# A change to a kernel

A Trainium2 kernel in raw Bass. Each change is traced through the code before it is run; then its result is given, and at the end why.

## The inputs

From the reference program:

~~~python
D_MODEL = 1024
BATCH = 1
SEQ = 256
DEPTH = 2
D_FF = 2816
RET_HEADS = 4
RET_QK_DIM = 128
RET_V_DIM = 128
RET_CHUNK = 128
MLA_HEADS = 8
MLA_NOPE = 64
MLA_ROPE = 32
MLA_V = 64
Q_LORA = 256
KV_LORA = 128
Q_BLOCK = 128
ROPE_THETA = 10000.0
EPS = 1e-6
RET_Q_W = RET_HEADS * RET_QK_DIM
RET_V_W = RET_HEADS * RET_V_DIM
IN_SPLITS = [RET_Q_W, RET_Q_W, RET_V_W, RET_V_W, Q_LORA, KV_LORA, MLA_ROPE]
IN_WIDTH = sum(IN_SPLITS)
IN_OFFSETS = list(np.cumsum(IN_SPLITS)[:-1])
MIX_WIDTH = RET_HEADS * RET_V_DIM + MLA_HEADS * MLA_V
DEPTH_2 = 1
GRID_W = 64
ATTN_HEADS = 8
ATTN_KV_HEADS = 2
GQA_GROUP = ATTN_HEADS // ATTN_KV_HEADS
HEAD_DIM = 64
ROPE_AXIS_DIM = HEAD_DIM // 2
HGRN_HEADS = 4
HGRN_DK = 128
HGRN_DV = 128
HGRN_CHUNK = 32
HGRN_SCALE = HGRN_DK ** -0.5
N_GROUPS = 4
EXPERTS_PER_GROUP = 8
N_EXPERTS = N_GROUPS * EXPERTS_PER_GROUP
TOP_K = 2
D_EXPERT = 512
ATTN_Q_W = ATTN_HEADS * HEAD_DIM
ATTN_KV_W = ATTN_KV_HEADS * HEAD_DIM
HGRN_K_W = HGRN_HEADS * HGRN_DK
def setup_inputs(seed=0):
    out = dict(first_inputs(seed))
    for name, value in second_inputs(seed + 1).items():
        if name != "x":
            out[name + "_2"] = value
    return out
def setup_inputs(seed=0):
    import zlib
    import numpy as np
    out = dict(_drawn_inputs(seed))
    spreads = {}
    factors = {'ret_head_norm': 3.318,
     'q_lat_norm': 7.483,
     'kv_lat_norm': 6.282,
     'qn_nope': 5.081,
     'qn_rope': 8.0,
     'kn_nope': 8.0,
     'kn_rope': 8.0,
     'g_mix_2': 3.902,
     'q_norm_2': 8.0,
     'k_norm_2': 8.0,
     'hgrn_norm_2': 18.97,
     'lb_fwd_2': 3.49,
     'lb_bwd_2': 3.903,
     'b_router_group_2': 30.456,
     'b_router_expert_2': 64.0,
     'g_ffn_2': 8.0,
     'w_router_group_2': 3.465,
     'w_router_expert_2': 3.402,
     'w_exp_gate_2': 3.228,
     'w_exp_up_2': 3.019,
     'w_exp_down_2': 3.013}
    for name, (base, spread) in spreads.items():
        noise = np.random.default_rng([zlib.crc32(name.encode()), seed]).standard_normal(out[name].shape)
        drawn = base * np.exp(spread * noise) if base else spread * noise
        out[name] = __import__('jax').numpy.asarray(drawn.astype(out[name].dtype))
    for name, factor in factors.items():
        out[name] = (out[name] * factor).astype(out[name].dtype)
    return out
~~~

## The kernel

This version passes the check below. Parts that the changes do not touch are left out, as marked.

~~~python
import math
from contextlib import ExitStack
import numpy as np
import concourse.bass as bass
from concourse import mybir
ACT = mybir.ActivationFunctionType
ALU = mybir.AluOpType
F32 = mybir.dt.float32
F32R = mybir.dt.float32r
I32 = mybir.dt.int32
AX = mybir.AxisListType.X
P = 128
D = 1024
S = 256
T = S // P
KC = D // P
# ... lines 17 to 21 left out
HALF = 1024
# ... lines 23 to 25 left out
RH, RD = 4, 128
# ... lines 27 to 31 left out
AH, AKV, AD = 8, 2, 64
GH, GD, GC = 4, 128, 32
# ... lines 34 to 36 left out
NG, EG, NE, FE = 4, 8, 32, 512
BS = 32
Q = P // BS
MAXB = 2 * S // BS + NE
FK = FE // P
LOGITS = NG + NE
RING = 3
def constants():
    lg = np.log(1.0 - 2.0 ** (-5.0 - np.arange(RH, dtype=np.float64)))
    m, c = np.arange(P)[:, None, None], np.arange(S)[None, None, :]
    rel = (c - m).astype(np.float64)
# ... lines 48 to 56 left out
    same = np.arange(P)[:, None] // GC == np.arange(P)[None, :] // GC
    later = np.arange(P)[None, :] >= np.arange(P)[:, None]
    reach = np.stack([same & later, same & later.T], axis=1).astype(np.int32)
    carry = np.broadcast_to((np.arange(HALF) % GC != 0).astype(np.float32), (P, HALF))
    p, k = np.arange(P)[:, None], np.arange(MAXB + 1)[None, :]
    slots = p % BS + BS * k
    ids = np.arange(NE)[None, :]
# ... lines 64 to 71 stand in the diff
TWO_PI = (6.28125, 1.9350051879882812e-3, 3.019916050561733e-7)
PI_BELOW = 3.1415925
def program(nc, a, out, stages):
    with ExitStack() as ctx:
        def sb(name, shape, dt=F32):
            return ctx.enter_context(nc.sbuf_tensor(name, shape, dt))
        def sem(name):
            return ctx.enter_context(nc.semaphore(name))
        base = (nc.sbuf_base + 31) // 32 * 32
        KB = 1024
        def at(name, shape, kb, dt=F32):
            return nc.alloc_sbuf_tensor_at(name, shape, dt, offset=base + int(kb * KB))
# ... lines 84 to 87 left out
        xn = at("xn", [P, T, D], 104)
        hhi = at("hhi", [P, KC, S], 112, F32R)
        hlo = at("hlo", [P, KC, S], 120, F32R)
        gain = at("gain", [P, D], 128)
# ... lines 92 to 153 left out
        gate = [at(f"gate{c}", [P, T, 512], 132 + 4 * c) for c in range(4)]
# ... lines 155 to 162 left out
        sin_m = at("sin_m", [P, T, ROPE // 2], 199.125)
        g_ret = at("g_ret", [P, RH * RD], 199.25)
        g_lat = at("g_lat", [P, LAT], 201.25)
# ... lines 166 to 172 stand in the diff
        both = at("both", [P, T, NE], 122)
        place = at("place", [P, T, 2, NE], 122.25)
        e8 = at("e8", [P, T, NE], 122.75)
        g4 = at("g4", [P, T, 6, NG], 123)
        x8 = at("x8", [P, T, 6, EG], 123.25)
        blocks = at("blocks", [P, 3, NE], 123.75)
        over = at("over", [P, NE, S // BS - 1], 125)
# ... lines 180 to 202 stand in the diff
        freq = at("freq", [P, NF], 144)
        sums = at("sums", [P, 2, MH, T], 205.25)
        bank = [ctx.enter_context(nc.psum_tensor(f"bank{i}", [P, 512], F32)) for i in range(8)]
        Y = bank[0:4]
        GU = bank[4:6]
# ... lines 208 to 217 left out
        xn_ready = sem("xn_ready")
# ... lines 219 to 226 left out
        y_ready = sem("y_ready")
# ... lines 228 to 312 left out
        route_loaded = sem("route_loaded")
# ... lines 314 to 321 left out
        rows_done = sem("rows_done")
        rows_ready = sem("rows_ready")
# ... lines 324 to 344 stand in the diff
        b0, m0 = 0, SLOTS - 1
        moe = stages[-1][0] == "moe"
# ... lines 347 to 428 left out
        def _(sp):
            sp.dma_start(x[:], a["x"][0].rearrange("(t p) d -> p t d", p=P)).then_inc(x_loaded, 16)
            sp.dma_start(ident[:], a["ident"]).then_inc(x_loaded, 16)
            def load_constants():
                sp.dma_start(pos_i[:], a["positions"]).then_inc(consts_loaded, 16)
                sp.dma_start(freq[:], a["freq"]).then_inc(consts_loaded, 16)
                sp.dma_start(decay[:], a["decay"]).then_inc(consts_loaded, 16)
                sp.dma_start(causal[:], a["causal"]).then_inc(consts_loaded, 16)
            def ffn_batch(i, par, cols, wait):
                _, l, n = plan[i][0]
                wg, wu, wd = (a[f"ffn{n}_w_{w}"] for w in ("gate", "up", "down"))
                for j in range(3):
                    if wait is not None:
                        sp.wait_ge(lo_ready, wait[j])
                    if j < 2:
                        src = (wg, wu)[j][l, :, bass.ds(cols * 2 * P, 2 * P)].rearrange("(k p) f -> p k f", p=P)
                        dst = raw[:, par, j, :].rearrange("p (k f) -> p k f", f=2 * P)
                    else:
                        src = wd[l, bass.ds(cols * 2 * P, 2 * P), :].rearrange("(h p) n -> p h n", p=P)
                        dst = raw[:, par, j, :].rearrange("p (h n) -> p h n", n=D)
                    sp.dma_start(dst, src).then_inc(raw_landed[par][j], 16)
            def mid_batch(i, k, wait):
                par = (plan[i][1] + k) % 2
                for j in range(3):
                    if wait is not None:
                        sp.wait_ge(lo_ready, wait[j])
                    src, n = (mid_jobs(plan[i][0][1]) if plan[i][0][0] == "mid" else mix2_jobs())[3 * k + j]
                    dst = raw[:, par, j, 0:2 * n]
                    if len(src.shape) == 3:
                        dst = dst.rearrange("p (k n) -> p k n", n=src.shape[2])
                    sp.dma_start(dst, src).then_inc(raw_landed[par][j], 16)
            for i, (st, b, m) in enumerate(plan):
                before = [None if i == 0 else last_use(i - 1, batches(i - 1) - 2 + k) for k in range(2)]
                if st[0] == "ffn":
# ... lines 463 to 467 left out
                    with sp.Fori(0, 4) as r:
                        for k in range(2):
                            ffn_batch(i, (b + 3 + k) % 2, r * 2 + (3 + k), [w + r * 12 for w in last_use(i, k + 1)])
                else:
                    for k in range(batches(i)):
                        mid_batch(i, k, before[k] if k < 2 else last_use(i, k - 2))
# ... lines 474 to 486 stand in the diff
                    for k in range(2):
                        for w in last_use(last, batches(last) - 2 + k):
                            sp.wait_ge(lo_ready, w)
                expert(0, 0, None)
                sp.wait_ge(tr_ready, 4 * columns_index(last) + 12)
                expert(2, 2, None)
                sp.wait_ge(x_ready, 4 * last + 4)
                expert(1, 1, None)
                sp.wait_ge(cum_ready, 1)
# ... lines 496 to 501 left out
            sp.wait_ge(x_ready, 4 * len(stages))
            sp.dma_start(out[0].rearrange("(t p) d -> p t d", p=P), x[:]).then_inc(stored, 16)
            sp.wait_ge(stored, 16)
        @block.gpsimd
        def _(gp):
            last_mid = None
            for i, (st, b, m) in enumerate(plan):
                name = {"ffn": f"ffn{st[-1]}_norm", "mid": "mix_norm", "mix2": "g_mix_2"}[st[0]]
                if i:
                    gp.wait_ge(xn_ready, 2 * i)
                gp.dma_start(gain[:], a[name][layer(st):layer(st) + 1, :].broadcast_to([P, D])).then_inc(gain_loaded, 16)
                if st[0] == "mix2":
                    gp.wait_ge(xn_ready, 2 * i + 2)
                    for dst, src in [(axial[:], a["axial"]), (lb_in[:], a["lb_cols"]),
                                     (g_hn[:], a["hgrn_norm_2"][0:1, :].broadcast_to([P, GD]))]:
                        gp.dma_start(dst, src).then_inc(m2_loaded, 16)
                    gp.wait_ge(tr_ready, 4 * columns_index(i) + 4)
                    for dst, src in [(carry[:], a["carry"]), (reach[:], a["reach"])]:
                        gp.dma_start(dst, src).then_inc(late_loaded, 16)
# ... lines 521 to 523 left out
                    for e, src in enumerate((a["q_norm_2"], a["k_norm_2"])):
                        gp.dma_start(g_64[:, e, :], src[0:1, :].broadcast_to([P, AD])).then_inc(late_loaded, 16)
                if st[0] == "mid":
# ... lines 527 to 535 left out
                    ]:
                        gp.dma_start(dst, src.broadcast_to([P, dst.shape[1]])).then_inc(mgain_loaded, 16)
            if moe:
                i = len(plan)
                gp.wait_ge(aqk_ready, 2)
# ... lines 541 to 548 stand in the diff
                ]:
                    gp.dma_start(dst, src).then_inc(route_loaded, 16)
        @block.scalar
        def _(act):
            def split_hi(st, par, value, job, half, m, slot, inc=1):
# ... lines 554 to 556 left out
                src = landed_view(par, st, job, half)
                nc.scalar.activation(slot_view(whi, slot, src), src, ACT.Copy).then_inc(hi_ready, inc)
            def columns(n):
                for g in range(4):
                    t, h = g // 2, g % 2
                    act.wait_ge(tr_ready, 4 * n + g + 1)
                    nc.scalar.activation(hhi[:, 4 * h:4 * h + 4, t * P:(t + 1) * P],
                                         TR[g][:].rearrange("p (k c) -> p k c", c=P),
                                         ACT.Copy).then_inc(hhi_ready, 1)
# ... lines 566 to 569 left out
            def ffn(i):
                st, b, m = plan[i]
                base = 22 * kind_index(i)
                def window(c, o, r, last=False):
# ... lines 574 to 576 left out
                    nc.scalar.activation(th[:, o % 2, :], GU[o % 2][:, 0:S], ACT.Tanh, scale=0.5).then_inc(th_ready, 1)
                    split_hi(st, (b + k) % 2, batch_value(b + k, r), 2, o % 2, m + 3 * c, m + 3 * o, 3 if tail else 1)
                    act.wait_ge(actf_ready, base + c + 1)
                    nc.scalar.activation(act_hi[:, o % 2, :], act_f[:, o % 2, :], ACT.Copy).then_inc(acthi_ready, 1)
# ... lines 581 to 603 left out
            def mixer(i):
# ... lines 605 to 609 left out
                for t in range(T):
                    nc.scalar.activation(b4[:, t, :], bank[t][:, 0:CB], ACT.Copy).then_inc(b4_ready, 1)
# ... lines 612 to 614 left out
                for t in range(T):
                    act.wait_ge(lattr_ready, 2 * z + t + 1)
                    nc.scalar.activation(lat_hi[:, :, t * P:(t + 1) * P],
                                         bank[6 + t][:, 0:LAT].rearrange("p (k c) -> p k c", c=P),
                                         ACT.Copy).then_inc(lathi_ready, 1)
# ... lines 620 to 671 left out
            def mixer2(i):
# ... lines 673 to 679 left out
                def factors(d):
# ... lines 681 to 686 left out
                    last = GC - 1 if d == 0 else 0
# ... lines 688 to 717 left out
                for t in range(T):
                    nc.scalar.activation(g_v[:, t, :], bank[4 + t][:], ACT.Copy).then_inc(v2_ready, 1)
                splits(21)
                product(9)
                for t in range(T):
                    nc.scalar.activation(aqkv[:, t, 0:512], bank[6 + t][:], ACT.Copy).then_inc(aq2_ready, 1)
# ... lines 724 to 727 left out
                for t in range(T):
                    nc.scalar.activation(aqkv[:, t, 512:768], bank[4 + t][:, 0:S], ACT.Copy).then_inc(aq2_ready, 1)
# ... lines 730 to 732 left out
                for t in range(T):
                    nc.scalar.activation(g_g[:, t, :], bank[6 + t][:], ACT.Tanh, scale=0.5).then_inc(hgth_ready, 1)
# ... lines 735 to 749 left out
                for g in range(6):
# ... lines 751 to 753 left out
                    dst = aT_q[0:AD, 4 * e:4 * e + 4, t * P:(t + 1) * P] if e < 2 else aT_k[0:AD, :, t * P:(t + 1) * P]
                    nc.scalar.activation(dst, bank[2 + g % 4][0:AD, 0:n * P].rearrange("p (h c) -> p h c", c=P),
                                         ACT.Copy).then_inc(aT_ready, 1)
# ... lines 757 to 780 left out
            def experts(i):
                n = columns_index(i)
                for g in range(4):
                    t, h = g // 2, g % 2
                    act.wait_ge(tr_ready, 4 * n + g + 1)
                    nc.scalar.activation(hcol[:, 4 * h:4 * h + 4, t * P:(t + 1) * P],
                                         TR[g][:].rearrange("p (k c) -> p k c", c=P), ACT.Copy).then_inc(hhi_ready, 1)
# ... lines 788 to 790 left out
                nc.scalar.activation(x8[:, :, 1, :], x8[:, :, 0, :], ACT.Exp).then_inc(eexp_ready, 1)
                act.wait_ge(rows_done, 1)
# ... lines 793 to 813 stand in the diff
                nc.scalar.activation(turns[:], ang[:], ACT.Sin, scale=0.5).then_inc(sines_ready, 1)
                for (s_, n0, n1) in ((sin_r, 0, RD // 2), (sin_m, RD // 2, NF)):
                    nc.scalar.activation(s_[:], ang[:, :, n0:n1], ACT.Sin).then_inc(sines_ready, 1)
                nc.scalar.preload_act_table(ACT.Tanh)
            nc.scalar.preload_act_table(ACT.Tanh)
            for i, (st, b, m) in enumerate(plan):
# ... lines 820 to 830 left out
        def _(dve):
            steps = [0]
            def link(*ins):
                for step in ins:
                    steps[0] += 1
                    step.then_inc(dve_step, 1)
                dve.wait_ge(dve_step, steps[0])
            def split_lo(st, par, job, half, m, slot, inc=1):
                dve.wait_ge(hi_ready, m + 1)
                src = landed_view(par, st, job, half)
                nc.vector.tensor_tensor(slot_view(wlo, slot, src), src,
                                        slot_view(whi, slot, src).bitcast(F32), ALU.subtract).then_inc(lo_ready, inc)
# ... lines 843 to 856 left out
            def columns(n):
                for g in range(4):
                    t, h = g // 2, g % 2
                    dve.wait_ge(hhi_ready, 4 * n + g + 1)
                    nc.vector.tensor_tensor(hlo[:, 4 * h:4 * h + 4, t * P:(t + 1) * P],
                                            TR[g][:].rearrange("p (k c) -> p k c", c=P),
                                            hhi[:, 4 * h:4 * h + 4, t * P:(t + 1) * P].bitcast(F32),
                                            ALU.subtract).then_inc(hlo_ready, 1)
            def update_x(i, scale):
                dve.wait_ge(y_ready, i + 1)
# ... lines 867 to 871 left out
            def ffn(i):
                st, b, m = plan[i]
                base = 22 * kind_index(i)
                def window(c, o, last=False):
# ... lines 876 to 885 left out
                    nc.vector.tensor_tensor(act_lo[:, o % 2, :], act_f[:, o % 2, :],
                                            act_hi[:, o % 2, :].bitcast(F32), ALU.subtract).then_inc(actlo_ready, 1)
# ... lines 888 to 913 left out
            def mixer(i):
# ... lines 915 to 917 left out
                def rope(t, o, src, ready):
                    c = cos_r[:, t:t + 1, :].broadcast_to([P, 2 * RH, RD // 2])
                    s_ = sin_r[:, t:t + 1, :].broadcast_to([P, 2 * RH, RD // 2])
                    xx = src.rearrange("p (g d) -> p g d", d=RD // 2)
# ... lines 922 to 1049 left out
            def mixer2(i):
# ... lines 1051 to 1072 left out
                def log_sums(d):
# ... lines 1074 to 1079 left out
                    mid, last = (GC // 2, GC - 1) if d == 0 else (GC // 2 - 1, 0)
                    nc.vector.tensor_tensor(chunks(g_t), chunks(g_b), column(g_b, mid), ALU.subtract).then_inc(t2_ready, 1)
                    nc.vector.tensor_tensor(chunks(g_ee[d]), column(g_b, last), chunks(g_b), ALU.subtract).then_inc(t2_ready, 1)
                def weigh(d):
# ... lines 1084 to 1087 left out
                    for n, (h0, h1) in enumerate(halves(d)):
                        to = chunks(g_kh1)[:, :, h0:h1]
# ... lines 1090 to 1096 left out
                def states(d):
                    dve.wait_ge(dec2_ready, d + 1)
                    for s_ in range(NCH - 1):
# ... lines 1100 to 1106 left out
                        src = bank[4 + k % 2]
# ... lines 1108 to 1212 left out
                for t in range(T):
                    nc.vector.tensor_tensor(yy[:, t, 0:512].rearrange("p (h d) -> p h d", d=AD),
                                            bank[t][:].rearrange("p (h d) -> p h d", d=AD),
                                            sums[:, 1, :, t:t + 1].broadcast_to([P, AH, AD]), ALU.mult).then_inc(ya_ready, 1)
# ... lines 1217 to 1223 left out
                for c in range(2):
                    product(24 + c)
                    link(*[nc.vector.scalar_tensor_tensor(h_sq[:, t, :], gate[2 + c][:, t, :], 1.0,
                                                          bank[4 + 2 * c + t][:], ALU.add, ALU.mult) for t in range(T)])
                    for t in range(T):
                        w = merged[:, t, c * 512:(c + 1) * 512]
                        nc.vector.tensor_tensor(w, w, h_sq[:, t, :], ALU.add).then_inc(merged_ready, 1)
                    dve.wait_ge(merged_ready, 2 * c + 2)
# ... lines 1232 to 1249 stand in the diff
                first_slot = route[:, c:c + MAXB + 1]
                c += MAXB + 1
                slot_of = route[:, c:c + MAXB + 1]
                c += MAXB + 1
                limits = route[:, c:c + S // BS - 1]
                c += S // BS - 1
                iota = route[:, c:c + NE]
                V = nc.vector
                def value(j, t=slice(0, T)):
                    return one[:, t, j:j + 1]
                def first_of(hit, tmp, width, o):
                    ids = low[:, 0:width].rearrange("p (o w) -> p o w", o=1).broadcast_to([P, T, width])
# ... lines 1262 to 1268 stand in the diff
                gl = logits[:, :, 0:NG]
                link(V.tensor_reduce(value(0), gl, AX, ALU.max))
                V.tensor_tensor(g4[:, :, 0, :], gl, value(0).broadcast_to([P, T, NG]), ALU.subtract).then_inc(glogits_ready, 1)
# ... lines 1272 to 1287 left out
                V.tensor_tensor(x8[:, :, 0, :], x8[:, :, 5, :], value(4).broadcast_to([P, T, EG]),
                                ALU.subtract).then_inc(elogits_ready, 1)
# ... lines 1290 to 1316 left out
                V.tensor_copy(cum[:, 1:NE + 1], blocks[:, 1, :]).then_inc(cum_ready, 1)
                link(V.tensor_tensor(blocks[:, 0, :], blocks[:, 1, :], blocks[:, 0, :], ALU.subtract))
                dve.wait_ge(cum_ready, 1)
                link(*[V.scalar_tensor_tensor(e8[:, t, :], blocks[:, 0, :], float(BS), bank[5][:, t * NE:(t + 1) * NE],
                                              ALU.mult, ALU.add) for t in range(T)])
                link(*[V.tensor_tensor(place[:, t, e, :], pick[:, t, e, :], e8[:, t, :], ALU.mult) for t in range(T) for e in range(2)])
                link(*[V.tensor_reduce(one[:, t, 2:4], place[:, t, :, :], AX, ALU.add) for t in range(T)])
                for v, col in enumerate((2, 3, 10, 11)):
# ... lines 1325 to 1362 stand in the diff
                pf = small[:, 0, 0:T]
                link(nc.vector.tensor_copy(pf, pos_i[:]))
# ... lines 1365 to 1375 left out
            for i, (st, b, m) in enumerate(plan):
                norm_rows(i)
                if i == 0:
                    first_splits(0)
                columns(columns_index(i))
                if i == 0:
# ... lines 1382 to 1388 stand in the diff
        @block.tensor
        def _(pe):
            def three(o, sh, sl, mh, ml, first, last):
                nc.tensor.matmul(o, sh, mh, start=first, stop=False)
# ... lines 1393 to 1404 left out
            def ffn(i):
                st, b, m = plan[i]
                base = 22 * kind_index(i)
                def gate_up(o, mg, mu, sg_, su_, used=1):
                    for e, (mm, slot) in enumerate([(mg, sg_), (mu, su_)]):
# ... lines 1410 to 1415 left out
                        ins.then_inc(split_used, used if e else 1)
                def down(c, o, mm, slot, first, last, used=1):
# ... lines 1418 to 1425 left out
                    if last:
                        ins.then_inc(y_ready, 1)
                    else:
                        ins.then_inc(split_used, used)
# ... lines 1430 to 1442 left out
            def mixer(i):
                st, b, m = plan[i]
                z = kind_index(i)
                def use(ins, job, half):
                    last = (job, half) == (3 * batches(i) - 1, 1)
                    ins.then_inc(y_ready if last else split_used, 2 if (job, half) == (1, 0) else 1)
# ... lines 1449 to 1519 left out
                for g in range(8):
# ... lines 1521 to 1524 left out
                    src = (q, kf)[o]
# ... lines 1526 to 1555 left out
            def mixer2(i):
                st, b, m = plan[i]
                def use(ins, job, half):
                    last = (job, half) == (3 * batches(i) - 1, 1)
# ... lines 1560 to 1701 left out
            def experts(i):
                for t in range(T):
                    pe.wait_ge(xn_ready, 2 * i + t + 1)
                    for h in range(2):
                        for k in range(4):
                            ins = nc.tensor.transpose(TR[2 * t + h][:, k * P:(k + 1) * P],
# ... lines 1708 to 1730 stand in the diff
                nc.tensor.matmul(bank[5][:, NE:2 * NE], before, both[:, 1, :], start=False, stop=True)
                nc.tensor.matmul(bank[5][:, 2 * NE:3 * NE], ones, both[:, 0, :], start=True, stop=False)
                nc.tensor.matmul(bank[5][:, 2 * NE:3 * NE], ones, both[:, 1, :], start=False, stop=True).then_inc(counts_done, 1)
                pe.wait_ge(diag_ready, 1)
                for h in range(2):
                    ins = nc.tensor.matmul(bank[6 + h][:], ones, diag[:, 4 * h:4 * h + 4, :].rearrange("p v c -> p (v c)"),
# ... lines 1737 to 1778 stand in the diff
                    with pe.Fori(lo, hi) as k:
                        block_of(k, j, (round_ + 1) * 16)
                pe.wait_ge(cum_ready, 1)
                with pe.Fori(0, NE // RING) as r:
                    for j in range(RING):
                        expert(r * RING + j, j, r)
                for e in range(NE // RING * RING, NE):
# ... lines 1786 to 1793 stand in the diff
                columns(columns_index(i), xn, xn_ready, [2 * i + t + 1 for t in range(T)])
                {"ffn": ffn, "mid": mixer, "mix2": mixer2}[st[0]](i)
            if moe:
                experts(len(plan))
STAGES = [st for l in range(DEPTH) for st in (("ffn", l, 1), ("mid", l), ("ffn", l, 2))] + [("mix2",), ("moe",)]
# ... lines 1799 to 1808 stand in the diff
    out = nc.dram_tensor("out", (1, S, D), F32, kind="ExternalOutput").ap()
    program(nc, aps, out, STAGES)
    r = run_bass_kernel_spmd(nc, [{f"in_{k}": v for k, v in arrays.items()}], core_ids=[0])
    return r.results[0]["out"]
~~~

## The check

Each version is built for the chip and then run in the instruction-level simulator with its race detector on. The run must end, and the outputs must be finite and agree with the reference within bounds. A version can fail by a data race, a semaphore race, a deadlock, NaN or inf, wrong values, a read of memory that it has not written, or a refusal by the build. The simulator fills memory that was never written with NaN and refuses most reads of bytes that still belong to an earlier tile.

## Change 1, to the kernel above

~~~diff
--- before.py
+++ after.py
@@ -64,8 +64,7 @@
     parts = [ids - 64, BS * k, slots, BS * np.arange(1, S // BS)[None, :], ids]
     route = np.concatenate([np.broadcast_to(w, (P, w.shape[1])) for w in parts], axis=1).astype(np.float32)
     before = np.triu(np.ones((P, P)), 1)
-    stack = p % BS == np.arange(BS)[None, :]
-    square = np.concatenate([before, np.ones((P, P)), stack], axis=1).astype(np.float32)
+    square = np.concatenate([before, np.ones((P, P))], axis=1).astype(np.float32)
     return {"route": np.ascontiguousarray(route), "square": square, "axial": np.ascontiguousarray(axial.astype(np.float32)), "reach": reach, "carry": np.ascontiguousarray(carry),
             "ident": np.eye(P, dtype=np.float32), "decay": decay.astype(np.float32),
             "causal": mask.astype(np.float32), "freq": np.ascontiguousarray(freq)}
@@ -166,7 +165,8 @@
         g_q = at("g_q", [P, QD], 202.75)
         g_k = at("g_k", [P, QD], 203.125)
         small = at("small", [P, 6, 64], 203.5)
-        expert_w = [[at(f"expert_w{e}{w}", [P, 4 * HALF], kb + 16 * w) for w in range(3)] for e, kb in enumerate((0, 48, 142))]
+        expert_gu = [at(f"expert_gu{e}", [P, KC, Q, 2 * P], kb) for e, kb in enumerate((0, 48, 142))]
+        expert_dn = [at(f"expert_dn{e}", [P, FK, D], kb + 32) for e, kb in enumerate((0, 48, 142))]
         hcol = at("hcol", [P, KC, S], 112)
         logits = at("logits", [P, T, LOGITS], 120)
         pick = at("pick", [P, T, 2, NE], 121)
@@ -180,23 +180,22 @@
         cum = at("cum", [P, NE + 1], 124.25, I32)
         one = at("one", [P, T, 12], 124.5)
         diag = at("diag", [P, 8, P], 126)
-        gu_sb = at("gu_sb", [P, 2, FE], 132)
-        y_sb = at("y_sb", [P, D], 136)
+        y_sb = at("y_sb", [P, D // Q], 136)
         h_e = at("h_e", [P, KC, BS], 140)
-        e_th = at("e_th", [P, FK, BS], 141)
-        e_sg = at("e_sg", [P, FK, BS], 141.5)
-        e_hid = at("e_hid", [P, FK, BS], 190)
-        take = at("take", [P, T, BS], 190.5)
-        take2 = at("take2", [P, T, BS], 190.75)
-        w_router = at("w_router", [P, KC, NE], 200)
-        w_group = at("w_group", [P, KC, NG], 201)
+        e_th = at("e_th", [P, FE // Q], 141)
+        e_sg = at("e_sg", [P, FE // Q], 141.5)
+        e_hid = at("e_hid", [P, FE // Q], 190)
+        e_hidT = at("e_hidT", [P, FK, BS], 190.5)
+        take = at("take", [P, T, BS], 132)
+        hits = at("hits", [P, 2 * T, BS], 132.5)
+        w_router = at("w_router", [P, KC, LOGITS], 200)
         b_router = at("b_router", [P, LOGITS], 201.25)
         route = at("route", [P, 2 * NE + 2 * (MAXB + 1) + S // BS - 1], 192.5)
-        square = at("square", [P, 2 * P + BS], 193.5)
+        square = at("square", [P, 2 * P], 193.5)
         rows4 = at("rows4", [P, 4, S], 194.75)
         give = at("give", [P, S], 198.75)
         give2 = at("give2", [P, S], 191)
-        rel = at("rel", [P, T, 2, MAXB + 1], 202.25)
+        rel = at("rel", [P, 2 * T, MAXB + 1], 202.25)
         pos_i = at("pos_i", [P, T], 205, I32)
         ang = at("ang", [P, T, NF], 142)
         turns = at("turns", [P, T, NF], 143)
@@ -324,21 +323,20 @@
         cum_ready = sem("cum_ready")
         gu_landed = [sem(f"gu_landed{e}") for e in range(RING)]
         down_landed = [sem(f"down_landed{e}") for e in range(RING)]
-        acc_open = sem("acc_open")
         take_step = sem("take_step")
         take_ready = sem("take_ready")
         gathered = sem("gathered")
         he_ready = sem("he_ready")
         gu_done = sem("gu_done")
-        gu_copied = sem("gu_copied")
-        turned = sem("turned")
         eth_ready = sem("eth_ready")
         esg_ready = sem("esg_ready")
+        hid_step = sem("hid_step")
         ehid_ready = sem("ehid_ready")
         ydown_done = sem("ydown_done")
         y_copied = sem("y_copied")
         give_step = sem("give_step")
         give_ready = sem("give_ready")
+        half_given = sem("half_given")
         given = sem("given")
         OPEN = 1
         plan = []
@@ -474,13 +472,16 @@
                         if i == k == 0:
                             load_constants()
             def expert(e, j, used):
-                for w, name in enumerate(("gate", "up", "down")):
-                    src = a[f"w_exp_{name}_2"][0, bass.ds(e, 1)].rearrange("e (p k) n -> p (e k n)", p=P)
-                    if w == 0 and used is not None:
-                        sp.wait_ge(gu_done, used * 2)
-                    if w == 2 and used is not None:
-                        sp.wait_ge(ydown_done, used * 2)
-                    sp.dma_start(expert_w[j][w][:], src).then_inc(gu_landed[j] if w < 2 else down_landed[j], 16)
+                if used is not None:
+                    sp.wait_ge(gu_done, used)
+                for h in range(2):
+                    src = a["exp_gu"][bass.ds(e, 1), :, h * 4096:(h + 1) * 4096].rearrange("e p n -> p (e n)")
+                    dst = expert_gu[j][:, 4 * h:4 * h + 4, :, :].rearrange("p k q n -> p (k q n)")
+                    sp.dma_start(dst, src).then_inc(gu_landed[j], 16)
+                if used is not None:
+                    sp.wait_ge(ydown_done, used)
+                src = a["exp_dn"][bass.ds(e, 1), :, :].rearrange("e p n -> p (e n)")
+                sp.dma_start(expert_dn[j][:].rearrange("p k n -> p (k n)"), src).then_inc(down_landed[j], 16)
             if moe:
                 last = len(plan) - 1
                 if plan:
@@ -541,8 +542,7 @@
                 gp.dma_start(gain[:], a["g_ffn_2"][0:1, :].broadcast_to([P, D])).then_inc(gain_loaded, 16)
                 gp.wait_ge(ya_ready, 2)
                 for dst, src in [
-                    (w_group[:], a["w_router_group_2"][0].rearrange("(p k) n -> p k n", p=P)),
-                    (w_router[:], a["w_router_expert_2"][0].rearrange("(p k) n -> p k n", p=P)),
+                    (w_router[:], a["router"]),
                     (b_router[:, 0:NG], a["b_router_group_2"][0:1, :].broadcast_to([P, NG])),
                     (b_router[:, NG:], a["b_router_expert_2"][0:1, :].broadcast_to([P, NE])),
                     (route[:], a["route"]), (square[:], a["square"]),
@@ -793,21 +793,13 @@
                 for h in range(2):
                     nc.scalar.activation(rows4[:, 2 * h:2 * h + 2, :].rearrange("p v c -> p (v c)"), bank[6 + h][:],
                                          ACT.Copy).then_inc(rows_ready, 1)
-                act.wait_ge(gathered, 1)
-                nc.scalar.activation(h_e[:].rearrange("p k s -> p (k s)"), bank[6][:, 0:KC * BS], ACT.Copy).then_inc(he_ready, 1)
                 act.wait_ge(cum_ready, 1)
                 total = act.value_load(cum[0:1, NE:NE + 1], min_val=NE, max_val=MAXB)
                 with act.Fori(0, total) as k:
-                    act.wait_ge(gu_done, k * 2 + 1)
-                    nc.scalar.activation(gu_sb[:, 0, :], GU[0][:], ACT.Copy).then_inc(gu_copied, 1)
-                    act.wait_ge(turned, k + 1)
-                    nc.scalar.activation(e_th[:].rearrange("p c s -> p (c s)"), bank[7][:, 0:FK * BS], ACT.Tanh,
-                                         scale=0.5).then_inc(eth_ready, 1)
-                    act.wait_ge(gathered, k + 2)
-                    nc.scalar.activation(h_e[:].rearrange("p k s -> p (k s)"), bank[6][:, 0:KC * BS],
-                                         ACT.Copy).then_inc(he_ready, 1)
-                    act.wait_ge(ydown_done, k * 2 + 1)
-                    nc.scalar.activation(y_sb[:, 0:512], GU[0][:], ACT.Copy).then_inc(y_copied, 1)
+                    act.wait_ge(gu_done, k + 1)
+                    nc.scalar.activation(e_th[:], bank[4][:, 0:P], ACT.Tanh, scale=0.5).then_inc(eth_ready, 1)
+                    act.wait_ge(ydown_done, k + 1)
+                    nc.scalar.activation(y_sb[:], bank[5][:, 0:D // Q], ACT.Copy).then_inc(y_copied, 1)
             def sines():
                 nc.scalar.preload_act_table(ACT.Sin)
                 act.wait_ge(angles_ready, 1)
@@ -1232,18 +1224,15 @@
                 columns(columns_index(i) + 2)
                 splits(59)
                 update_x(i, 0.5)
-            def norm_rows(i, permuted=False):
+            def norm_rows(i):
                 dve.wait_ge(squares_ready, 2 * i + 2)
                 link(mean_eps(0, T, D))
                 r = small[:, 3, 0:T]
                 rsqrt(T, r)
                 dve.wait_ge(gain_loaded, 16 * (i + 1))
                 for t in range(T):
-                    to, xx, gg_ = xn[:, t, :], x[:, t, :], gain[:]
-                    if permuted:
-                        to = to.rearrange("p (k c) -> p c k", k=KC)
-                        xx, gg_ = (w.rearrange("p (c k) -> p c k", k=KC) for w in (xx, gg_))
-                    nc.vector.scalar_tensor_tensor(to, xx, r[:, t:t + 1], gg_, ALU.mult, ALU.mult).then_inc(xn_ready, 1)
+                    nc.vector.scalar_tensor_tensor(xn[:, t, :], x[:, t, :], r[:, t:t + 1], gain[:],
+                                                   ALU.mult, ALU.mult).then_inc(xn_ready, 1)
             def experts(i):
                 low = route[:, 0:NE]
                 c = NE
@@ -1262,7 +1251,7 @@
                     link(V.tensor_tensor(tmp, hit, ids, ALU.mult))
                     link(V.tensor_reduce(value(o), tmp, AX, ALU.min))
                     link(V.tensor_tensor(hit, ids, value(o).broadcast_to([P, T, width]), ALU.is_equal))
-                dve.wait_ge(route_loaded, 96)
+                dve.wait_ge(route_loaded, 80)
                 dve.wait_ge(logits_done, 1)
                 link(V.tensor_tensor(logits[:], bank[4][:, 0:T * LOGITS].rearrange("p (t n) -> p t n", t=T),
                                      b_router[:].rearrange("p (o n) -> p o n", o=1).broadcast_to([P, T, LOGITS]), ALU.add))
@@ -1325,38 +1314,36 @@
                     for t in range(T):
                         ins = V.tensor_scalar(diag[:, 2 * v + t, :], ident[:], one[:, t, col:col + 1], None, ALU.mult)
                 ins.then_inc(diag_ready, 1)
-                link(*[V.tensor_tensor(rel[:, t, e, :], one[:, t, 2 + e:3 + e].broadcast_to([P, MAXB + 1]), first_slot, ALU.subtract)
+                link(*[V.tensor_tensor(rel[:, 2 * t + e, :], one[:, t, 2 + e:3 + e].broadcast_to([P, MAXB + 1]), first_slot, ALU.subtract)
                        for t in range(T) for e in range(2)])
-                def tokens_to_slots(k, kk, value_):
-                    for t in range(T):
-                        V.tensor_scalar(take[:, t, :], iota, rel[:, t, 0, kk], None, ALU.is_equal)
-                        ins = V.tensor_scalar(take2[:, t, :], iota, rel[:, t, 1, kk], None, ALU.is_equal)
-                    ins.then_inc(take_step, 1)
+                def tokens_to_slots(kk, value_):
+                    V.tensor_tensor(hits[:], iota.rearrange("p (o s) -> p o s", o=1).broadcast_to([P, 2 * T, BS]),
+                                    rel[:, :, kk].broadcast_to([P, 2 * T, BS]), ALU.is_equal).then_inc(take_step, 1)
                     dve.wait_ge(take_step, value_)
-                    V.tensor_tensor(take[:], take[:], take2[:], ALU.add).then_inc(take_ready, 1)
-                tokens_to_slots(0, slice(0, 1), 1)
-                dve.wait_ge(acc_open, 1)
+                    by_token = hits[:].rearrange("p (t e) s -> p t e s", e=2)
+                    V.tensor_tensor(take[:], by_token[:, :, 0, :], by_token[:, :, 1, :], ALU.add).then_inc(take_ready, 1)
+                def slots_to_columns(value_):
+                    dve.wait_ge(gathered, value_)
+                    V.transpose(h_e[:].rearrange("p k s -> p (k s)"), bank[6][:, 0:D // Q]).then_inc(he_ready, 1)
+                tokens_to_slots(slice(0, 1), 1)
+                slots_to_columns(1)
                 dve.wait_ge(rows_ready, 2)
                 total = dve.value_load(cum[0:1, NE:NE + 1], min_val=NE, max_val=MAXB)
                 with dve.Fori(0, total) as k:
-                    dve.wait_ge(gathered, k + 1)
-                    tokens_to_slots(k + 1, bass.ds(k + 1, 1), k + 2)
-                    dve.wait_ge(gu_done, k * 2 + 2)
-                    V.tensor_copy(gu_sb[:, 1, :], GU[1][:]).then_inc(gu_copied, 1)
+                    tokens_to_slots(bass.ds(k + 1, 1), k + 2)
+                    dve.wait_ge(eth_ready, k + 1)
+                    V.scalar_tensor_tensor(e_sg[:], e_th[:], 1.0, bank[4][:, 0:P], ALU.add, ALU.mult).then_inc(esg_ready, 1)
+                    dve.wait_ge(esg_ready, k + 1)
+                    V.tensor_tensor(e_hid[:], e_sg[:], bank[4][:, P:2 * P], ALU.mult).then_inc(hid_step, 1)
+                    dve.wait_ge(hid_step, k + 1)
+                    V.transpose(e_hidT[:].rearrange("p k s -> p (k s)"), e_hid[:]).then_inc(ehid_ready, 1)
+                    slots_to_columns(k + 2)
                     dve.wait_ge(given, k + 1)
                     V.scalar_tensor_tensor(give[:], rows4[:, 0, :], slot_of[:, bass.ds(k, 1)], rows4[:, 2, :], ALU.is_equal, ALU.mult)
                     V.scalar_tensor_tensor(give2[:], rows4[:, 1, :], slot_of[:, bass.ds(k, 1)], rows4[:, 3, :],
                                            ALU.is_equal, ALU.mult).then_inc(give_step, 1)
                     dve.wait_ge(give_step, k + 1)
                     V.tensor_tensor(give[:], give[:], give2[:], ALU.add).then_inc(give_ready, 1)
-                    dve.wait_ge(eth_ready, k + 1)
-                    V.scalar_tensor_tensor(e_sg[:].rearrange("p c s -> p (c s)"), e_th[:].rearrange("p c s -> p (c s)"), 1.0,
-                                           bank[7][:, 0:FK * BS], ALU.add, ALU.mult).then_inc(esg_ready, 1)
-                    dve.wait_ge(esg_ready, k + 1)
-                    V.tensor_tensor(e_hid[:].rearrange("p c s -> p (c s)"), e_sg[:].rearrange("p c s -> p (c s)"),
-                                    bank[7][:, FK * BS:2 * FK * BS], ALU.mult).then_inc(ehid_ready, 1)
-                    dve.wait_ge(ydown_done, k * 2 + 2)
-                    V.tensor_copy(y_sb[:, 512:D], GU[1][:]).then_inc(y_copied, 1)
                 update_x(i, 1.0)
             def angles():
                 dve.wait_ge(consts_loaded, 64)
@@ -1382,7 +1369,7 @@
                     angles()
                 {"ffn": ffn, "mid": mixer, "mix2": mixer2}[st[0]](i)
             if moe:
-                norm_rows(len(plan), permuted=True)
+                norm_rows(len(plan))
                 nc.vector.memset(give[:], 0.0).then_inc(give_ready, 1)
                 nc.vector.memset(y_sb[:], 0.0).then_inc(y_copied, 1)
                 experts(len(plan))
@@ -1708,23 +1695,24 @@
                                                       xn[:, t, (4 * h + k) * P:(4 * h + k + 1) * P], ident[:])
                         ins.then_inc(tr_ready, 1)
                 pe.wait_ge(hhi_ready, 4 * columns_index(i) + 4)
-                pe.wait_ge(route_loaded, 96)
-                for t in range(T):
-                    for w, c0, c1 in ((w_group, 0, NG), (w_router, NG, LOGITS)):
-                        for k in range(KC):
-                            ins = nc.tensor.matmul(bank[4][:, t * LOGITS + c0:t * LOGITS + c1], hcol[:, k, t * P:(t + 1) * P],
-                                                   w[:, k, :], start=k == 0, stop=k == KC - 1)
+                pe.wait_ge(route_loaded, 80)
+                for t in range(T):
+                    for k in range(KC):
+                        ins = nc.tensor.matmul(bank[4][:, t * LOGITS:(t + 1) * LOGITS], hcol[:, k, t * P:(t + 1) * P],
+                                               w_router[:, k, :], start=k == 0, stop=k == KC - 1)
                 ins.then_inc(logits_done, 1)
                 pe.wait_ge(give_ready, 1)
                 pe.wait_ge(y_copied, 1)
-                def scatter(first, last):
-                    for t in range(T):
-                        for h in range(2):
-                            ins = nc.tensor.matmul(Y[2 * t + h][:], give[:, t * P:(t + 1) * P], y_sb[:, h * 512:(h + 1) * 512],
-                                                   start=first, stop=last, skip_group_check=True)
+                for c in range(4):
+                    nc.tensor.matmul(Y[c][:, 0:2], give[:, 0:P], give[:, 0:2], start=True, stop=False, skip_group_check=True)
+                def scatter(part, last):
+                    for t, q_ in (((0, 0), (0, 2), (1, 1), (1, 3)), ((0, 1), (0, 3), (1, 0), (1, 2)))[part]:
+                        rows_ = slice(BS * q_, BS * (q_ + 1))
+                        ins = nc.tensor.matmul(Y[2 * t + q_ // 2][:, (q_ % 2) * S:(q_ % 2 + 1) * S], give[rows_, t * P:(t + 1) * P],
+                                               y_sb[rows_, :], start=False, stop=last, tile_position=(BS * q_, 0),
+                                               skip_group_check=True)
                     return ins
-                scatter(True, False).then_inc(acc_open, 1)
-                before, ones, stack = square[:, 0:P], square[:, P:2 * P], square[:, 2 * P:]
+                before, ones = square[:, 0:P], square[:, P:2 * P]
                 pe.wait_ge(picks_ready, 1)
                 nc.tensor.matmul(bank[5][:, 0:NE], before, both[:, 0, :], start=True, stop=True)
                 nc.tensor.matmul(bank[5][:, NE:2 * NE], ones, both[:, 0, :], start=True, stop=False)
@@ -1737,42 +1725,38 @@
                                            start=True, stop=True)
                 ins.then_inc(rows_done, 1)
                 def gather():
-                    for k in range(KC):
-                        for t in range(T):
-                            ins = nc.tensor.matmul(bank[6][:, k * BS:(k + 1) * BS], xn[:, t, k * P:(k + 1) * P], take[:, t, :],
-                                                   start=t == 0, stop=t == 1)
+                    for t in range(T):
+                        for q_ in range(Q):
+                            ins = nc.tensor.matmul(bank[6][BS * q_:BS * (q_ + 1), 0:D // Q], take[:, t, :],
+                                                   xn[:, t, q_ * (D // Q):(q_ + 1) * (D // Q)], start=t == 0, stop=t == 1,
+                                                   tile_position=(0, BS * q_))
                     ins.then_inc(gathered, 1)
                 pe.wait_ge(take_ready, 1)
                 pe.wait_ge(rows_ready, 2)
                 gather()
                 def block_of(k, j, landed):
-                    wg, wu, wd = (expert_w[j][w][:].rearrange("p (k n) -> p k n", k=n) for w, n in enumerate((KC, KC, FK)))
                     pe.wait_ge(gu_landed[j], landed * 2)
                     pe.wait_ge(he_ready, k + 1)
-                    pe.wait_ge(y_copied, k * 2 + 1)
-                    for o, w in enumerate((wg, wu)):
-                        for c in range(KC):
-                            q_ = c % Q
-                            ins = nc.tensor.matmul(GU[o][BS * q_:BS * (q_ + 1), :], h_e[:, c, :], w[:, c, :], start=c < Q, stop=c >= Q,
-                                                   tile_position=(0, BS * q_))
-                        ins.then_inc(gu_done, 1)
+                    for c in range(KC):
+                        for q_ in range(Q):
+                            ins = nc.tensor.matmul(bank[4][BS * q_:BS * (q_ + 1), 0:2 * P], h_e[:, c, :], expert_gu[j][:, c, q_, :],
+                                                   start=c == 0, stop=c == KC - 1, tile_position=(0, BS * q_))
+                    ins.then_inc(gu_done, 1)
                     pe.wait_ge(give_ready, k + 1)
-                    scatter(False, False).then_inc(given, 1)
-                    pe.wait_ge(gu_copied, k * 2 + 2)
-                    for o in range(2):
-                        for c in range(FK):
-                            lhs = gu_sb[:, o, :].rearrange("p (m c) -> p c m", c=FK)[:, c, :]
-                            ins = nc.tensor.matmul(bank[7][:, (FK * o + c) * BS:(FK * o + c + 1) * BS], lhs, stack, start=True, stop=True)
-                    ins.then_inc(turned, 1)
+                    pe.wait_ge(y_copied, k + 1)
+                    scatter(0, False).then_inc(half_given, 1)
                     pe.wait_ge(take_ready, k + 2)
                     gather()
+                    pe.wait_ge(half_given, k + 1)
+                    scatter(1, False).then_inc(given, 1)
                     pe.wait_ge(down_landed[j], landed)
                     pe.wait_ge(ehid_ready, k + 1)
-                    for h in range(2):
-                        for c in range(FK):
-                            ins = nc.tensor.matmul(GU[h][BS * c:BS * (c + 1), :], e_hid[:, c, :], wd[:, c, h * 512:(h + 1) * 512],
-                                                   start=True, stop=True, tile_position=(0, BS * c))
-                        ins.then_inc(ydown_done, 1)
+                    for c in range(FK):
+                        for q_ in range(Q):
+                            ins = nc.tensor.matmul(bank[5][BS * q_:BS * (q_ + 1), 0:D // Q], e_hidT[:, c, :],
+                                                   expert_dn[j][:, c, q_ * (D // Q):(q_ + 1) * (D // Q)],
+                                                   start=c == 0, stop=c == FK - 1, tile_position=(0, BS * q_))
+                    ins.then_inc(ydown_done, 1)
                 def expert(e, j, round_):
                     lo = pe.value_load(cum[0:1, bass.ds(e, 1)], min_val=0, max_val=MAXB)
                     hi = pe.value_load(cum[0:1, bass.ds(e + 1, 1)], min_val=1, max_val=MAXB)
@@ -1786,8 +1770,10 @@
                     expert(e, e % RING, e // RING)
                 total = pe.value_load(cum[0:1, NE:NE + 1], min_val=NE, max_val=MAXB)
                 pe.wait_ge(give_ready, total + 1)
-                pe.wait_ge(y_copied, total * 2 + 1)
-                scatter(False, True).then_inc(y_ready, 1)
+                pe.wait_ge(y_copied, total + 1)
+                scatter(0, False).then_inc(half_given, 1)
+                pe.wait_ge(half_given, total + 1)
+                scatter(1, True).then_inc(y_ready, 1)
             pe.wait_ge(x_loaded, 32)
             nc.tensor.transpose(bank[0][:, 0:P], ident[:], ident[:]).then_inc(split_used, OPEN)
             for i, (st, b, m) in enumerate(plan):
@@ -1799,10 +1785,17 @@
 def kernel(**inputs):
     import concourse.bacc as bacc
     from concourse.bass_utils import run_bass_kernel_spmd
-    arrays = {k: np.ascontiguousarray(v) for k, v in inputs.items() if not k.startswith("lb_")}
+    packed = ("w_exp_gate_2", "w_exp_up_2", "w_exp_down_2", "w_router_group_2", "w_router_expert_2")
+    arrays = {k: np.ascontiguousarray(v) for k, v in inputs.items() if not k.startswith("lb_") and k not in packed}
     arrays["positions"] = np.ascontiguousarray(np.asarray(inputs["positions"])[0].reshape(T, P).T)
     bounds = np.stack([np.asarray(inputs["lb_fwd_2"]), np.asarray(inputs["lb_bwd_2"])])
     arrays["lb_cols"] = np.ascontiguousarray(bounds.reshape(2, 2, GH, GD).transpose(3, 0, 1, 2))
+    gate, up, down, group, expert = (np.asarray(inputs[k])[0] for k in packed)
+    gu = np.stack([w.reshape(NE, Q, KC, BS, Q, P).transpose(0, 1, 3, 2, 4, 5) for w in (gate, up)], axis=5)
+    arrays["exp_gu"] = np.ascontiguousarray(gu.reshape(NE, P, 2 * KC * FE))
+    arrays["exp_dn"] = np.ascontiguousarray(down.reshape(NE, Q, FK, BS, D).transpose(0, 1, 3, 2, 4).reshape(NE, P, FK * D))
+    router = np.concatenate([group, expert], axis=1)
+    arrays["router"] = np.ascontiguousarray(router.reshape(KC, P, LOGITS).transpose(1, 0, 2))
     arrays.update(constants())
     nc = bacc.Bacc("TRN2", target_bir_lowering=False, num_devices=1)
     aps = {k: nc.dram_tensor(f"in_{k}", v.shape, mybir.dt.from_np(v.dtype), kind="ExternalInput").ap() for k, v in arrays.items()}
~~~

### Trace

1. The hunks in order.
- `constants`: `square` loses `stack`, leaving [128, 256].
- Allocation: `expert_gu` at 0/48/142 KiB and `expert_dn` 32 KiB above each; `y_sb` is [P, 256]; `e_hidT`, `hits` and `take` move; `w_router` is [P, 8, 36]; `rel` becomes [P, 4, 49].
- Semaphores: `acc_open`, `gu_copied` and `turned` go; `hid_step` and `half_given` come.
- SP: expert loads from `exp_gu` and `exp_dn`, reuse counts halved.
- GpSimd: one router DMA instead of two.
- ACT: loop cut to a tanh and one copy from bank 5; the `h_e` copies go.
- DVE: `norm_rows` loses `permuted`; `hits`, two `V.transpose`; the route wait becomes 80.
- PE: router, opening matmuls, two-part `scatter`, `gather`, `block_of`, tail.
- Host: weights packed.

2. Space. `expert_gu` is 8·4·256·4 = 32768 bytes, `expert_dn` 4·1024·4 = 16384, so each set fills 48 KiB: 0–48, 48–96, 142–190, as before. `e_hid` is 190–190.5, `e_hidT` 190.5–191, `give2` 191–192. `take` is 132–132.25, `hits` 132.5–133, `y_sb` 136–137, `h_e` 140–141, `e_th` and `e_sg` fill 141–142. `w_router` takes 1152 bytes, 200–201.125, below `b_router` at 201.25. `take` now lies over `gate[0]`; its first write follows `logits_done` and the route loads, after the mixer's work. No overlap among live tiles shows.

3. Route count. The list has `w_router`, two `b_router` slices, `route`, `square`: 5·16 = 80. Both printed waits say 80.

4. Does the router still meet the right rows? `xn` is now in natural order, so `hcol[p, k]` is feature 128k+p. The host's `router.reshape(KC, P, LOGITS).transpose(1, 0, 2)` gives [p, k] = row 128k+p, group columns first. Agreement. Bank 4's second token group starts with `start=True`; by the Trainium skill's PSUM page that clears bits, not data, so the first group's logits stay.

5. Gather layout. `bank[6][32q+s, j]` is slot s, feature 256q+j. `V.transpose` works in independent 32×32 blocks (the VectorE page), so `h_e[32q+i, c, s]` is feature 256q+32c+i. The host splits D as (Q, KC, BS) and moves it to (Q, BS) on partitions, KC next: the same index. Columns follow as (Q', 2, P), matching `[P, KC, Q, 2 * P]`; stacking on axis 5 puts gate before up.

6. Gate/up. `bank[4][32q'+s, 0:128]` is gate for F = 128q'+f, columns 128:256 are up. `e_hid[32q'+s, f]` transposes to `e_hidT[32q'+i, c, s]` with F = 128q'+32c+i. `down.reshape(NE, Q, FK, BS, D).transpose(0, 1, 3, 2, 4)` has that index. The result in bank 5 at 32q+s is output columns 256q..256q+255. Each DVE op there has at most one PSUM input. For `start=c == 0` per quadrant, the cleared zero region is only that quadrant, so the four interleaved groups do not erase each other.

7. Scatter. Part 0 is (0,0)→Y[0], (0,2)→Y[1], (1,1)→Y[2], (1,3)→Y[3]; part 1 is (0,1)→Y[0], (0,3)→Y[1], (1,0)→Y[2], (1,2)→Y[3]. Columns `(q_ % 2) * S` place feature 256q correctly. `slot_of` repeats p%32+32k in each quadrant, so every 32-row band of `give` is the full slot set.
Could two row tiles write one bank together? Within a part the banks differ. Between parts PE waits `half_given` at k+1. From part 1 of k to part 0 of k+1, PE waits `give_ready` k+2, which DVE raises only after `given` k+1. Closed.

8. The opening writes only columns 0:2 with `start=True`. Is the rest of the bank stale? The bits of the whole bank are cleared over all four quadrants, so the first `start=False` scatter overwrites columns not yet written, and the first two accumulate onto 0 from the zeroed `give`. Block 0's scatter covers all 512 columns over its two parts. The opening is a full-height tile, and the first row tile comes after `he_ready` 1, which rests on a later `gathered`; PE matmuls complete in order. Part 0's final matmuls carry no stop, which the PSUM page calls without effect; `skip_group_check` is set.

9. Loop counts, k=0. DVE before the loop: take_step 1, take_ready 1; PE gathers → gathered 1; DVE → he_ready 1. PE: gu_done 1; give_ready 1 and y_copied 1 are met by the memsets; half_given 1; take_ready 2 (first act of DVE's iteration); gathered 2; given 1. DVE: eth_ready 1 from ACT, ehid_ready 1, gathered 2, he_ready 2, given 1, give_ready 2. PE: ydown_done 1; ACT: y_copied 2. Middle k=20: PE needs he_ready 21, give_ready 21, y_copied 21, take_ready 22; all produced by iteration 19 or the front of DVE's 20. Last, total at most 48: `rel` index reaches 48 of 49; the tail needs give_ready and y_copied total+1, half_given total+1. No cycle.

10. Reuse hazards.
- `take` and `hits` are rewritten in iteration k after DVE passed gathered k+1.
- `h_e` rewrite waits gathered k+2, after the gate/up matmuls on PE.
- `e_hidT` rewrite follows gu_done k+1, later on PE than the previous down.
- `e_th` rewrite by ACT follows gu_done k+1, which needed he_ready k+1, after DVE's earlier read.
- Bank 4: ACT reads, DVE waits `eth_ready`, PE's next write waits he_ready k+2, past `hid_step`.
- Bank 5: PE rewrites after y_copied k+2. Its counts were read by DVE before `ehid_ready`.
- Bank 6: PE waits rows_ready 2 once, then he_ready.
- `y_sb`: ACT writes after ydown_done k+1, PE's scatter reads lie earlier in order.
- `give`: rewritten after given k+1, so `acc_open` is not missed.
Same-engine reads after writes on DVE wait on `take_step`, `esg_ready`, `hid_step`, `give_step`. `y_copied` has two producers, yet ACT's first increment needs PE past wait 1, so no wait is ambiguous.

11. Loads. gu_done and ydown_done are now one per block, and the waits use `used` instead of `used * 2`. Two DMAs raise `gu_landed` by 32 a round, matching `landed * 2`; down raises 16. The callers with `used` are left out. The rearrange merges a size-1 `e`, a form the old source had too, also with an unmatched `e` stride.

12. Legality. Row tiles sit at 0/32/64/96 with operands starting there; column tiles match output partitions. `V.transpose` from PSUM to SBUF writes fp32 with sides that are multiples of 32; the Trainium skill does not say that 4-byte elements are refused. `hits` uses [P,4,32] broadcasts of two SBUF inputs, both from partition 0.

13. Weighing. No fault was found in layout, counts or ordering. The riskiest new access is the row-tiled accumulation into shared Y banks, closed by `pe.wait_ge(half_given, k + 1)` together with DVE's `given` wait. A builder rule on the fp32 transpose remains the main doubt. The forecast is a pass.

Verdict before the run: it passes the check (chance of passing: 84 in 100).

### Result

The version passed the check. It also gave the right result on a Trainium2 chip.

## Why change 1 passed

A near version failed with a data race:

~~~text
PsumBankConflict: PSUM bank conflict (core 0): PE WRITE(bank0) and the earlier PE WRITE(bank0) both use PSUM bank 0, partitions 0-31, and nothing orders them: the earlier instruction is PE instruction #7733 and engine PE is only synchronized with PE instructions through #7692. PSUM collision: two Tensor Engine matmuls from different row tiles (stationary operands at SBUF partitions 0 and 32, tiling mode 32x128) write the same PSUM bank quadrant (partitions 0-127 and 0-127) without ordering. The PE array runs different row tiles of one tiling mode concurrently; on trn2 this is NRT error 1004 (PSUM_COLLISION) at 4 or more fp32 columns per matmul and silently wrong sums at 1-2 columns.
[cut]
~~~

From that version to this one:

~~~diff
--- before.py
+++ after.py
@@ -337,4 +337,5 @@
         give_step = sem("give_step")
         give_ready = sem("give_ready")
+        half_given = sem("half_given")
         given = sem("given")
         OPEN = 1
@@ -1705,9 +1706,9 @@
                 for c in range(4):
                     nc.tensor.matmul(Y[c][:, 0:2], give[:, 0:P], give[:, 0:2], start=True, stop=False, skip_group_check=True)
-                def scatter(last):
-                    for n, (t, q_) in enumerate([(0, 0), (0, 2), (1, 1), (1, 3), (0, 1), (0, 3), (1, 0), (1, 2)]):
+                def scatter(part, last):
+                    for t, q_ in (((0, 0), (0, 2), (1, 1), (1, 3)), ((0, 1), (0, 3), (1, 0), (1, 2)))[part]:
                         rows_ = slice(BS * q_, BS * (q_ + 1))
                         ins = nc.tensor.matmul(Y[2 * t + q_ // 2][:, (q_ % 2) * S:(q_ % 2 + 1) * S], give[rows_, t * P:(t + 1) * P],
-                                               y_sb[rows_, :], start=False, stop=last and n >= 4, tile_position=(BS * q_, 0),
+                                               y_sb[rows_, :], start=False, stop=last, tile_position=(BS * q_, 0),
                                                skip_group_check=True)
                     return ins
@@ -1742,9 +1743,11 @@
                                                    start=c == 0, stop=c == KC - 1, tile_position=(0, BS * q_))
                     ins.then_inc(gu_done, 1)
+                    pe.wait_ge(give_ready, k + 1)
+                    pe.wait_ge(y_copied, k + 1)
+                    scatter(0, False).then_inc(half_given, 1)
                     pe.wait_ge(take_ready, k + 2)
                     gather()
-                    pe.wait_ge(give_ready, k + 1)
-                    pe.wait_ge(y_copied, k + 1)
-                    scatter(False).then_inc(given, 1)
+                    pe.wait_ge(half_given, k + 1)
+                    scatter(1, False).then_inc(given, 1)
                     pe.wait_ge(down_landed[j], landed)
                     pe.wait_ge(ehid_ready, k + 1)
@@ -1769,5 +1772,7 @@
                 pe.wait_ge(give_ready, total + 1)
                 pe.wait_ge(y_copied, total + 1)
-                scatter(True).then_inc(y_ready, 1)
+                scatter(0, False).then_inc(half_given, 1)
+                pe.wait_ge(half_given, total + 1)
+                scatter(1, True).then_inc(y_ready, 1)
             pe.wait_ge(x_loaded, 32)
             nc.tensor.transpose(bank[0][:, 0:P], ident[:], ident[:]).then_inc(split_used, OPEN)
~~~

The easiest break is `scatter`, which now contracts 32 rows at a time: its matmuls are row tiles at `tile_position=(BS * q_, 0)`, and two of them, q_ 0 and q_ 1 for t = 0, add into the same bank, `Y[0]`. The PSUM page states that different row tiles may not access one bank at the same time and that software must order them; the message says the same.

The near version issued all eight matmuls in one loop, (0, 0) and (0, 1) both into `Y[0]`, with no wait between. The simulator reported bank 0 with stationary operands at partitions 0 and 32, which is that pair: in the printed code only q_ 0 and q_ 1 at t = 0 write `Y[0]` as row tiles, and the repair changes only how the scatter is split and ordered.

Here each part touches four different banks once. Part 0 ends in `.then_inc(half_given, 1)`, and `pe.wait_ge(half_given, k + 1)` stands before `scatter(1, False)`, with `gather()` between to fill the time. The tail has the same pair with `total + 1`. From part 1 back to the next part 0 the order runs through `given`: DVE waits `given` at k + 1 before it raises `give_ready` to k + 2, for which PE waits. One increment on the last matmul covers the part, since the TensorE page says that matmuls complete in program order.

The trace in hindsight. The forecast was right. Step 7 decided it: it asked whether two row tiles can meet in one bank and closed it with `half_given` within a block and `given` to `give_ready` between blocks. Its bank table recounts correctly. Step 1 says that `e_hidT` and `hits` move, but the diff adds both as new tiles; of the three only `take` moves. Step 10 holds on bank 5: "Its counts were read by DVE before `ehid_ready`" is true in DVE's order, since the `e8` operations precede the loop. Step 11 rested on left-out callers of `expert` for the reuse counts. Step 12 left the fp32 `V.transpose` out of PSUM open; the run settles that the build takes it and that its values are right, on the chip too.

To carry over. When a matmul is cut into row tiles that accumulate into shared PSUM banks, list tile and bank for each matmul and find a wait or an explicit drain between any two different row tiles of one tiling mode that write the same bank quadrant, across loop trips and in the tail as well.
